# A change to a kernel

A Trainium2 kernel in raw Bass. Each change is traced through the code before it is run; then its result is given, and at the end why.

## The inputs

From the reference program:

~~~python
D_MODEL = 1024
BATCH = 1
SEQ = 256
DEPTH = 2
D_FF = 2816
GDN_HEADS = 8
GDN_DK = 128
GDN_DV = 128
CONV_K = 4
CHUNK = 64
MLA_HEADS = 8
Q_LORA = 384
KV_LORA = 256
QK_NOPE = 128
QK_ROPE = 64
V_HEAD = 128
ROPE_THETA = 10000.0
Q_BLOCK = 128
EPS = 1e-6
N_MOD = 9
GDN_QK = GDN_HEADS * GDN_DK
GDN_V = GDN_HEADS * GDN_DV
GDN_CONV_C = 2 * GDN_QK + GDN_V
MLA_QK = QK_NOPE + QK_ROPE
IN_SIZES = (GDN_CONV_C, GDN_V, GDN_HEADS, GDN_HEADS, Q_LORA, KV_LORA, QK_ROPE, D_MODEL, D_MODEL)
N_IN = GDN_CONV_C + GDN_V + 2 * GDN_HEADS + Q_LORA + KV_LORA + QK_ROPE + 2 * D_MODEL
MEM_LEN = 256
RMS_EPS = 1e-6
NEG_INF = -1e30
FOX_HEAD_DIM = 64
FOX_HEADS = (D_MODEL // 2) // FOX_HEAD_DIM
DIFF_QK_DIM = 64
DIFF_V_DIM = 2 * DIFF_QK_DIM
DIFF_HEADS = (D_MODEL // 2) // DIFF_V_DIM
ATTN_IN_WIDTH = 3 * FOX_HEADS * FOX_HEAD_DIM + FOX_HEADS + DIFF_HEADS * (4 * DIFF_QK_DIM + DIFF_V_DIM)
MLSTM_HEADS = 4
MLSTM_V_DIM = D_MODEL // MLSTM_HEADS
MLSTM_QK_DIM = MLSTM_V_DIM // 2
def setup_inputs(seed=0):
    out = dict(first_inputs(seed))
    for name, value in second_inputs(seed + 1).items():
        if name != "x":
            out[name + "_2"] = value
    return out
def setup_inputs(seed=0):
    import zlib
    import numpy as np
    out = dict(_drawn_inputs(seed))
    spreads = {}
    factors = {'mla_q_lat_gain': 7.07,
     'mla_kv_lat_gain': 3.098,
     'mla_q_norm': 7.186,
     'mla_k_norm': 7.267,
     'mix_norm_2': 4.035,
     'xattn_norm_2': 8.0,
     'mem_norm_2': 8.0,
     'ffn_norm_2': 4.45,
     'diff_lq2_2': 4.779,
     'diff_lk2_2': 8.0,
     'diff_subln_2': 7.915,
     'mlstm_b_i_2': 8.0,
     'mlstm_head_norm_2': 8.0,
     'ffn_conv_b_2': 4.237,
     'final_norm_2': 2.812}
    for name, (base, spread) in spreads.items():
        noise = np.random.default_rng([zlib.crc32(name.encode()), seed]).standard_normal(out[name].shape)
        drawn = base * np.exp(spread * noise) if base else spread * noise
        out[name] = __import__('jax').numpy.asarray(drawn.astype(out[name].dtype))
    for name, factor in factors.items():
        out[name] = (out[name] * factor).astype(out[name].dtype)
    return out
~~~

## The kernel

This version passes the check below. Parts that the changes do not touch are left out, as marked.

~~~python
from contextlib import ExitStack
import math
import numpy as np
import concourse.bass as bass
from concourse import mybir
F32 = mybir.dt.float32
I32 = mybir.dt.int32
ALU = mybir.AluOpType
ACT = mybir.ActivationFunctionType
AXX = mybir.AxisListType.X
P = 128
T = 256
D = 1024
KD = D // P
DEPTH = 2
DFF = 2816
NF = DFF // P
EPS = 1e-6
RING = 5
AHEAD = 3
TPS = 16
# ... lines 22 to 38 left out
SLABS_1 = 33 + 17 + 3 + 8 + 4 + 3 + 2 + 4 + 4 + 33
# ... lines 40 to 70 left out
def columns(table):
    at, out = 0, {}
# ... lines 73 to 82 left out
class Count:
    def __init__(self):
        self.seen = {n: 0 for n in EVENTS}
    def value(self, name, more=0):
        return self.seen[name] + more
    def next(self, name, n=1):
        self.seen[name] += n
        return self.seen[name]
def build(nc, wstream, astream, crow, xT, memT, pos, par1, par2, pars, const, outT):
    ctx = ExitStack()
    with ctx:
        def sb(name, shape, dt=F32):
            return ctx.enter_context(nc.sbuf_tensor(name, shape, dt))
        def sem(name):
            return ctx.enter_context(nc.semaphore(name))
        ring = sb("ring", [P, RING, TPS * P])
# ... lines 99 to 118 left out
        arena = sb("arena", [P, 26200])
        psum = ctx.enter_context(nc.psum_tensor("psum", [P, 8, 512], F32))
# ... lines 121 to 130 left out
        def L2(layer, name, j=0):
            a = C2[name][0] + j
            return p2[:, layer, a:a + 1]
        def S(name, j=0):
            a = CS[name][0] + j
            return psm[:, a:a + 1]
        def area(at, *shape):
            n = int(np.prod(shape))
            v = arena[:, at:at + n]
            if len(shape) == 1:
                return v
            names = "abcd"[:len(shape)]
            kw = {m: s for m, s in zip(names, shape)}
            return v.rearrange(f"p ({' '.join(names)}) -> p {' '.join(names)}", **kw)
# ... lines 145 to 152 stand in the diff
        lat = area(12288, 6, T)
        ba = area(13824, 2, T)
        TMP = 14336
# ... lines 156 to 183 left out
        LB = area(TMP + 6144, 2, 2, 2, T)
# ... lines 185 to 207 left out
        slab_used = sem("slab_used")
        bank_free = sem("bank_free")
        products_for_dve = sem("products_for_dve")
        products_for_act = sem("products_for_act")
        operands_of_dve = sem("operands_of_dve")
        inputs_for_act = sem("inputs_for_act")
        operands_of_act = sem("operands_of_act")
        functions_for_dve = sem("functions_for_dve")
        sems = dict(operands_of_act=operands_of_act, functions_for_dve=functions_for_dve, operands_of_dve=operands_of_dve, inputs_for_act=inputs_for_act)
        landed = [sem(f"slab_landed{s}") for s in range(RING)]
        ada_landed = [sem(f"ada_landed{s}") for s in range(AHEAD)]
        ada_used = sem("ada_used")
        head_landed = [sem(f"head_landed{b}") for b in range(HEAD)]
        cond_in = sem("cond_in")
        norm_inputs_in = sem("norm_inputs_in")
        squares_summed = sem("squares_summed")
        norm_summed = sem("norm_summed")
        memory_moved = sem("memory_moved")
        conv_done = sem("conv_done")
        silu_done = sem("silu_done")
        fill_moved = sem("fill_moved")
# ... lines 229 to 234 stand in the diff
        y_out = sem("y_out")
        fills_ready = sem("fills_ready")
        arena_free = sem("arena_free")
        result_ready = sem("result_ready")
        def col(at, b, n=1):
            return small[:, at + b:at + b + n]
# ... lines 241 to 275 left out
                return 6 if j < DH - 1 else 0
            return 6 + j % 2
        def memory_bank(kind, job):
# ... lines 279 to 285 stand in the diff
            for b in range(HEAD):
                if b == 1:
                    sp.dma_start(condb[:], crow.broadcast_to((P, D))).then_inc(cond_in, 16)
                    sp.dma_start(x[:], xT).then_inc(norm_inputs_in, 16)
                    sp.dma_start(kst[:], const).then_inc(norm_inputs_in, 16)
                sp.dma_start(ring[:, b // 2, b % 2 * D:(b % 2 + 1) * D], astream[b]).then_inc(head_landed[b], 16)
            for b in range(HEAD, HEAD + AHEAD):
                sp.dma_start(aring[:, b % AHEAD], astream[b]).then_inc(ada_landed[b % AHEAD], 16)
            for dst, src in ((p1[:], par1.rearrange("l p n -> p l n")), (psm[:], pars),
                             (p2[:], par2.rearrange("l p n -> p l n")), (posi, pos.broadcast_to((P, T)))):
                sp.dma_start(dst, src).then_inc(inputs_in, 16)
            b = HEAD + AHEAD
            for i in range(SLABS):
# ... lines 299 to 304 left out
                if i >= RING:
                    sp.wait_ge(slab_used, i - RING + 1)
                sp.dma_start(ring[:, i % RING], wstream[i]).then_inc(landed[i % RING], 16)
                while i == RING - 1 and b < HEAD_ALL + AHEAD:
# ... lines 309 to 314 left out
        @block.gpsimd
        def _(pool):
            nc.gpsimd.memset(epsc[:], EPS)
# ... lines 318 to 325 stand in the diff
            at = [0]
            def slab_wait(i):
                pe.wait_ge(landed[i % RING], 16 * (i // RING + 1))
            def tile_at(slot, t, n=P):
                return ring[:, slot, t * P:t * P + n]
            def fresh():
                pe.wait_ge(bank_free, cnt.value("bank_free"))
            def linear(nt, kt, rhs, event=None, tps=TPS, burst=False, after={}):
                fresh()
# ... lines 335 to 337 left out
                for n in range(nt):
                    if n % 2 == 0:
                        if job >= 3 and not burst:
                            pe.wait_ge(bank_free, cnt.value("bank_free", job - 2))
                        job += 1
                    out = psum[:, (job - 1) % 4, (n % 2) * T:(n % 2 + 1) * T]
                    for k in range(kt):
                        if event and n == 0:
                            pe.wait_ge(sems[event], cnt.next(event))
                        if t == 0:
                            slab_wait(at[0])
# ... lines 349 to 352 left out
                        if t == tps or left == 0:
                            mm.then_inc(slab_used, 1)
# ... lines 355 to 359 left out
            def pairs(rhs, event, after=None):
                cnt.seen[event] += KD
                for s in range(NF):
                    slot = at[0] % RING
                    slab_wait(at[0])
                    if s >= 3:
                        pe.wait_ge(bank_free, cnt.value("bank_free", s - 2))
                    elif s == 0:
                        fresh()
                    for n in range(2):
                        for k in range(KD):
                            if s == 0 and n == 0:
                                pe.wait_ge(sems[event], cnt.value(event, k + 1 - KD))
                            mm = pe.matmul(psum[:, s % 4, n * T:(n + 1) * T],
                                           lhsT=tile_at(slot, n * KD + k), rhs=rhs(k), start=k == 0,
                                           stop=k == KD - 1)
                    mm.then_inc(slab_used, 1)
                    at[0] += 1
# ... lines 378 to 383 stand in the diff
                    slab_wait(at[0])
                    if j >= 3:
                        pe.wait_ge(bank_free, cnt.value("bank_free", j - 2))
                    for t in range(2):
                        for k in range(KD):
                            mm = pe.matmul(psum[:, j % 4, t * T:(t + 1) * T],
                                           lhsT=lhs(k)[:, t * P:(t + 1) * P],
                                           rhs=ring[:, at[0] % RING, k * T:(k + 1) * T], start=k == 0,
                                           stop=k == KD - 1)
                    mm.then_inc(slab_used, 1)
                    at[0] += 1
                cnt.seen["bank_free"] += nslab
            def down():
                first = at[0]
                rounds = first_down.index(first)
                units = [(p, m) for p in range(KD // 2) for m in range(NF // 2)]
                for j in range(11):
                    slot = at[0] % RING
                    new = down_sums[:, j % 2]
# ... lines 403 to 408 stand in the diff
                    mine = units[4 * j:4 * j + 4]
                    for p in sorted({p for p, m in mine}):
                        b = 4 - 4 * (p % 2)
                        if p >= 2 and mine[0][0] < p or p >= 2 and mine[0][1] == 0:
                            pe.wait_ge(bank_free, cnt.value("bank_free", p - 1))
                        for name, (bk, c) in quarter_sums.items():
                            need = dict(M6=2, M5=2, M7=2, M3=3).get(name, 0)
                            if need and p == mine[0][0]:
                                pe.wait_ge(weights_summed, 34 * rounds + 3 * j + need + (j >= 2))
                            out = psum[:, b + bk, c * P:(c + 1) * P]
                            for u, (q, m) in enumerate(mine):
                                if q != p:
                                    continue
                                x1, x2 = hidden[:, 2 * m], hidden[:, 2 * m + 1]
                                t = down_tokens[:, m]
                                w, v = dict(M1=(tile_at(slot, u), x1[:, 0:P]),
                                            M2=(tile_at(slot, 4 + u), x2[:, 0:P]),
                                            M3=(new[:, 3, u], x2[:, P:T]),
                                            M4=(tile_at(slot, 12 + u), t[:, 3]),
# ... lines 428 to 434 stand in the diff
                                    mm = None
                    if mm is None:
                        assert j == 10
                        pe.drain().then_inc(slab_used, 1)
                    else:
                        mm.then_inc(slab_used, 1)
                    at[0] += 1
                cnt.seen["bank_free"] += KD // 2
# ... lines 443 to 447 left out
            def norm():
                pe.wait_ge(squares_summed, cnt.next("squares_summed"))
                pe.matmul(psum[:, 7, 0:T], lhsT=ones, rhs=sq[:, 0], start=True, stop=False)
                pe.wait_ge(operands_of_act, cnt.next("operands_of_act"))
# ... lines 452 to 462 left out
            def memory_filler():
                first, base = at[0], 8 * (at[0] > DEPTH * SLABS_1 + SLABS_2 // 2)
                done = [0]
                at[0] += 8
                def fill(kind, tiles):
                    for f in range(done[0], done[0] + tiles):
                        job, a, k = f // TPS, f // KD % 2, f % KD
                        slot = (first + job) % RING
                        if f % TPS == 0:
                            slab_wait(first + job)
# ... lines 473 to 491 left out
            def attention(kind, fill=None, tiles=()):
                units = heads_plan(kind)
                n = len(units)
                for i in range(n + 2):
# ... lines 496 to 515 left out
                    if 0 <= i - 2 < n:
# ... lines 517 to 519 left out
                        for d in range(len(u["v"][0])):
                            bk = value_bank(kind, j)
# ... lines 522 to 537 left out
            def mixer_filler(layer):
                done = [0]
                base = 16 * layer
# ... lines 541 to 556 left out
            def branch_filler(layer):
                first = at[0]
# ... lines 559 to 687 left out
            def mla(layer, fill):
# ... lines 689 to 704 left out
                mm.then_inc(slab_used, 1)
                cnt.seen["bank_free"] += 4
                for src, point in enumerate(("query_root", "key_root")):
                    fill(point)
                    pe.wait_ge(roots_read, 5 * layer + 3 + src)
# ... lines 710 to 726 left out
            def cross(layer):
                linear(8, KD, lambda k: h2[:, k], event="operands_of_dve", after={1: norm})
                fresh()
                attention("mem")
                linear(8, KD, lambda k: h[:, k])
                pairs(lambda k: h2[:, k], "operands_of_dve", after=norm)
                down()
            pe.wait_ge(norm_inputs_in, 32)
            pe.wait_ge(fills_ready, 1)
            for layer in range(DEPTH):
                if layer == 0:
# ... lines 738 to 744 stand in the diff
                linear(24, KD, lambda k: h[:, k], event="operands_of_act",
                       after={11: latent_norms, 13: decay_columns, 19: lambda: head_sums(4)})
                fill = mixer_filler(layer)
                at[0] += 11
                delta_rule(layer, fill)
                mla(layer, fill)
# ... lines 751 to 757 stand in the diff
            token_roots()
            tokens_out(4, lambda k: h[:, k])
            fresh()
# ... lines 761 to 795 left out
        def _(act):
# ... lines 797 to 800 left out
            def norm(kt, shift=None, dst=None, squared=False, std=std[:]):
# ... lines 802 to 811 left out
                if shift is not None:
                    for k in range(kt):
                        act.wait_ge(inputs_for_act, cnt.next("inputs_for_act"))
                        E(dst[:, k], dst[:, k], ACT.Identity, bias=shift(k)).then_inc(operands_of_act, 1)
            def memory_gain(layer):
# ... lines 817 to 819 left out
                last.then_inc(operands_of_act, 1)
            def memory_evacuator(layer):
                first = DEPTH * SLABS_1 + layer * (SLABS_2 // 2) + 9 + 4
                done = [0]
                def evacuate(kind, tiles):
                    before = done[0] // TPS
                    done[0] += tiles
                    for job in range(before, done[0] // TPS):
                        act.wait_ge(slab_used, first + job + 1)
                        bank = psum[:, memory_bank(kind, job)].rearrange("p (a t) -> p a t", a=2)
                        n = 2 * (job % 4)
                        dst = xk[:, n:n + 2] if job < 4 else xvm[:, :, n * P:n * P + T]
                        E(dst, bank, ACT.Identity).then_inc(memory_moved, 1)
                return evacuate
            def roots(nb, scale, dst, squares=None, first=0):
# ... lines 835 to 840 left out
                act.drain()
                E(dst, dst, ACT.Exp, scale=-0.5)
                act.drain()
                E(squares[:, 0:nb], dst, ACT.Square).then_inc(functions_for_dve, 1)
            rs8b = rs8.rearrange("p (b a) t -> p b (a t)", a=2)
            sq4b = sq[:].rearrange("p (b a) t -> p b (a t)", a=2)
            def in_place(dst, func, event="functions_for_dve", scale=1.0, bias=0.0):
                act.wait_ge(inputs_for_act, cnt.next("inputs_for_act"))
                E(dst, dst, func, scale=scale, bias=bias).then_inc(sems[event], 1)
            def swiglu_gate():
                for s in range(NF):
# ... lines 852 to 857 stand in the diff
                    return psum[:, b].rearrange("p (a t) -> p a t", a=2)
                def used(j):
                    act.wait_ge(slab_used, base + 33 + j + 1)
# ... lines 861 to 863 left out
                def silu(c):
                    n = (8, 0, 16)[c // 4] + 2 * (c % 4)
                    act.wait_ge(conv_done, 12 * layer + c + 1)
                    E(qkv[:, n:n + 2], qkv[:, n:n + 2], ACT.Silu).then_inc(silu_done, 1)
                moved = [0]
                def move(point):
                    for job in range(moved[0], filled(point) // TPS):
                        act.wait_ge(slab_used, fill_slab(layer, job) + 1)
# ... lines 872 to 875 left out
                        elif job < 8:
                            E(zg[:, n:n + 2], b, ACT.Silu).then_inc(fill_moved, 1)
# ... lines 878 to 882 left out
                E(ba[:, 1], b[:, 1], ACT.Identity, bias=C("dt")).then_inc(bank_free, 1)
                act.drain()
                E(sp, ba[:, 1], ACT.Abs)
                act.drain()
                E(sp, sp, ACT.Exp, scale=-1.0)
                act.drain()
                E(sp, sp, ACT.Ln, bias=1.0)
                E(ba[:, 0], ba[:, 0], ACT.Sigmoid)
                for j in range(1, 4):
                    E(lat[:, 2 * j - 2:2 * j], used(j), ACT.Identity).then_inc(bank_free, 1)
                act.drain().then_inc(functions_for_dve, 1)
# ... lines 894 to 949 left out
            def attention(kind, evacuate=None, tiles=()):
                units = heads_plan(kind)
                n = len(units)
                for i in range(n + 2):
                    if i < n:
                        b = i % 2
                        act.wait_ge(inputs_for_act, cnt.next("inputs_for_act"))
                        for m in range(len(units[i]["maps"])):
                            for t in range(2):
                                src = LB[:, b, m, t]
                                if kind == "mem":
                                    src = psum[:, b * 2, t * T:(t + 1) * T]
# ... lines 962 to 970 left out
                    if 0 <= i - 1 < n:
                        act.wait_ge(products_for_act, cnt.next("products_for_act"))
                        bp = (i - 1) % 2
                        if units[i - 1]["causal"]:
                            E(PT[:, bp, 0], psum[:, 4 + bp, 0:T], ACT.Identity)
                            E(PT[:, bp, 1, P:T], psum[:, 4 + bp, T + P:2 * T], ACT.Identity
                              ).then_inc(operands_of_act, 1)
                        else:
                            E(PT[:, bp].rearrange("p a t -> p (a t)"), psum[:, 4 + bp], ACT.Identity
                              ).then_inc(operands_of_act, 1)
            def softplus_tail(v, w):
                act.wait_ge(inputs_for_act, cnt.next("inputs_for_act"))
                E(w, v, ACT.Abs)
                act.drain()
                E(w, w, ACT.Exp, scale=-1.0)
                act.drain()
                E(w, w, ACT.Ln, bias=1.0).then_inc(functions_for_dve, 1)
            def conv_silu(n):
                for s in range(n):
                    act.wait_ge(inputs_for_act, cnt.next("inputs_for_act"))
                    E(qkv[:, 2 * s:2 * s + 2], qkv[:, 2 * s:2 * s + 2], ACT.Silu
                      ).then_inc(functions_for_dve, 1)
            def gelu_gates(layer):
                a = C2["cb"][0]
                for s in range(NF):
                    act.wait_ge(inputs_for_act, cnt.next("inputs_for_act"))
                    E(gate4[:, 0], gate4[:, 0], ACT.Gelu_apprx_tanh, bias=p2[:, layer, a + s:a + s + 1]
                      ).then_inc(functions_for_dve, 1)
# ... lines 999 to 1004 left out
            E(condb[:], condb[:], ACT.Silu).then_inc(functions_for_dve, 1)
            act.wait_ge(fills_ready, 1)
            for layer in range(DEPTH):
                norm(KD, lambda k: mods[:, k:k + 1], h, layer > 0)
                if layer == 0:
                    act.wait_ge(inputs_in, 64)
                    a = C1["a_neg"][0]
                    E(p1[:, :, a:a + 1], p1[:, :, a:a + 1], ACT.Exp)
# ... lines 1013 to 1024 stand in the diff
            memory_gain(0)
            softplus_tail(fr[:, 0], fr[:, 1])
            evacuate = memory_evacuator(0)
            attention("fox", evacuate, FILL_FOX)
            act.wait_ge(inputs_for_act, cnt.next("inputs_for_act"))
            E(col(LAM, 0, 2), col(LAM, 0, 2), ACT.Exp).then_inc(functions_for_dve, 1)
# ... lines 1031 to 1043 left out
        def _(dve):
            cnt = Count()
            V = nc.vector
            D = dve.drain
# ... lines 1048 to 1051 left out
            def inverse_root(r=None, m=None, rr=None, events=1):
                r = std[:] if r is None else r
                m = ms[:] if m is None else m
                if events:
                    dve.wait_ge(functions_for_dve, cnt.next("functions_for_dve", events))
# ... lines 1057 to 1076 left out
                           op1=ALU.mult).then_inc(sems["inputs_for_act" if shifted else "operands_of_dve"], 1)
# ... lines 1078 to 1086 left out
            def scale_memory():
                root_of_mean(KD * P, stdm, msm)
                TT(memx, memx, both(stdm, KD), ALU.mult).then_inc(inputs_for_act, 1)
# ... lines 1090 to 1094 left out
            def jobs(nt, kt, tps=TPS, per=2):
                for j in range((nt + per - 1) // per):
                    n = min(per, nt - per * j)
                    last = (per * j + n) * kt - 1
                    dve.wait_ge(slab_used, cnt.value("slab_used", last // tps + 1))
                    yield per * j, n, psum[:, j % 4, 0:n * T].rearrange("p (a t) -> p a t", a=n)
                cnt.seen["slab_used"] += (nt * kt + tps - 1) // tps
            def copy_out(nt, kt, dst, tps=TPS):
                for n0, n, b in jobs(nt, kt, tps):
                    V.tensor_copy(dst(n0, n), b).then_inc(bank_free, 1)
            def residual(nt_kt, gcol, turn=None, scaled_to=None, gain=None):
                D()
                for n0, n, b in jobs(KD, nt_kt):
# ... lines 1108 to 1113 left out
                    last.then_inc(bank_free, 1)
                    D().then_inc(inputs_for_act, 1)
# ... lines 1116 to 1120 left out
                    if n0 < KD - 2:
                        dve.wait_ge(functions_for_dve, cnt.next("functions_for_dve"))
                        if n0 > 0:
                            TT(sq[:, 0:2], sq[:, 0:2], sq[:, n0:n0 + 2], ALU.add)
                        if n0 == KD - 4:
# ... lines 1126 to 1134 stand in the diff
                TT(t[:, :, 1], v[:, :, 1, 1], t[:, :, 0], ALU.subtract)
                D()
                return TT(t[:, :, 3], t[:, :, 1], v[:, :, 1, 0], ALU.subtract)
            def weight_sums(first, j):
                i = first + j
                w = ring[:, i % RING].rearrange("p (a t) -> p a t", a=4)
                new = down_sums[:, j % 2].rearrange("p a u t -> p a (u t)")
                dve.wait_ge(landed[i % RING], 16 * (i // RING + 1))
                if j >= 2:
                    dve.wait_ge(slab_used, i - 1)
                TT(new[:, 0], w[:, 2], w[:, 3], ALU.add)
                TT(new[:, 1], w[:, 0], w[:, 2], ALU.subtract).then_inc(weights_summed, 1)
                D()
                TT(new[:, 2], new[:, 0], w[:, 0], ALU.subtract).then_inc(weights_summed, 1)
                D()
                TT(new[:, 3], w[:, 1], new[:, 2], ALU.subtract).then_inc(weights_summed, 1)
# ... lines 1151 to 1163 stand in the diff
                def add_to_x(n, v, last=False):
                    if gcol is None:
                        return TT(x[:, n], x[:, n], v, ALU.add)
                    return STT(out=x[:, n], in0=v, scalar=mulc[:, gcol + n:gcol + n + 1], in1=x[:, n], op0=ALU.mult,
                               op1=ALU.add)
                first = cnt.value("slab_used")
                for j in range(11):
                    if j + 2 < 11:
                        weight_sums(first, j + 2)
                    if j in (2, 5, 8, 10):
                        n0 = 2 * ((j - 1) // 3) if j < 10 else KD - 2
# ... lines 1175 to 1197 stand in the diff
                                TS(scaled_to[:, k], x[:, k], gain(k), None, ALU.mult).then_inc(operands_of_dve, 1)
                    if turn is not None:
                        ada_sums(turn + j)
                    if j in (2, 5, 8):
                        dve.wait_ge(functions_for_dve, cnt.next("functions_for_dve"))
# ... lines 1203 to 1221 left out
            def swiglu(turn):
                for s in range(NF):
                    dve.wait_ge(functions_for_dve, cnt.next("functions_for_dve"))
                    cnt.next("slab_used")
                    TT(hidden[:, s], gate4[:, s % 4], psum[:, s % 4, T:2 * T], ALU.mult).then_inc(bank_free, 1)
                    ada_sums(turn + s)
                    before_down(s, turn + NF)
# ... lines 1229 to 1246 left out
            def conv_taps(dst, src, taps):
                nt = len(taps)
                first = 4 - nt
# ... lines 1250 to 1269 left out
            def attention(kind, scale, evacuate=None, tiles=()):
                units = heads_plan(kind)
                n = len(units)
                def stage(i):
# ... lines 1274 to 1276 left out
                    for m in range(nm):
                        s = psum[:, b * 2 + m].rearrange("p (a t) -> p a t", a=2)
                        dst = LB[:, b, m]
# ... lines 1280 to 1341 left out
                for i in range(n + 2):
# ... lines 1343 to 1346 left out
                    if 0 <= i - 2 < n and units[i - 2]["out"]:
                        dve.wait_ge(products_for_dve, cnt.next("products_for_dve"))
                        j = i - 2
                        bk = value_bank(kind, j)
# ... lines 1351 to 1357 left out
            def branch_evacuator(layer):
                first, done = layer * SLABS_1 + 66, [0]
# ... lines 1360 to 1387 left out
            def mixer_inputs(layer):
                base = layer * SLABS_1
# ... lines 1390 to 1436 left out
            def delta_rule(layer):
# ... lines 1438 to 1445 left out
                def product():
                    dve.wait_ge(products_for_dve, cnt.next("products_for_dve"))
# ... lines 1448 to 1526 left out
            def mla(layer):
                base = layer * SLABS_1
# ... lines 1529 to 1607 left out
            def angles():
# ... lines 1609 to 1634 left out
                D().then_inc(inputs_for_act, 1)
            dve.wait_ge(functions_for_dve, cnt.next("functions_for_dve"))
# ... lines 1637 to 1642 left out
            for layer in range(DEPTH):
                base = layer * SLABS_1
                now[0] = layer
                modulation(layer, 0)
                norm(x, KD, lambda k: mulc[:, k:k + 1], h, squared=True)
# ... lines 1648 to 1654 stand in the diff
                down(24, turn=base + 22)
                norm(x, KD, lambda k: mulc[:, 8 + k:9 + k], h, squared=True)
                ada_sums(base + 33)
# ... lines 1658 to 1662 left out
                for n0, n, b in jobs(8, KD):
                    v = gates[:, 8 + n0:8 + n0 + n]
                    TT(v, v, b, ALU.mult)
                    D()
                    TT(v, v, gates[:, n0:n0 + n], ALU.add).then_inc(bank_free, 1)
                if layer == 1:
# ... lines 1669 to 1675 stand in the diff
                    down(40, scaled_to=h, gain=lambda k: L2(0, "mix", k))
                ada_sums(base + SLABS_1)
            V.memset(kz, 0.0)
# ... lines 1679 to 1681 left out
            for n0, n, b in jobs(17, KD):
                if n0 < 8:
                    TT(qa[:, n0:n0 + n], b, both(std[:]), ALU.mult).then_inc(bank_free, 1)
                elif n0 < 16:
# ... lines 1686 to 1689 left out
                    last.then_inc(bank_free, 1)
                else:
                    TT(fr[:, 0], b[:, 0], std[:], ALU.mult).then_inc(bank_free, 1)
# ... lines 1693 to 1698 left out
            D().then_inc(inputs_for_act, 1)
            token_roots()
            for n0, n, b in jobs(8, KD):
# ... lines 1702 to 1710 left out
                last.then_inc(bank_free, 1)
            dve.wait_ge(functions_for_dve, cnt.next("functions_for_dve"))
# ... lines 1713 to 1803 left out
def weight_tiles(w):
    w = np.asarray(w)
    k, n = w.shape
    full = -(-n // P) * P
    if full != n:
        w = np.concatenate([w, np.zeros((k, full - n), w.dtype)], 1)
    return w.reshape(k // P, P, full // P, P).transpose(2, 0, 1, 3)
def slabs_of(*parts, tps=TPS):
    tiles = np.concatenate([p.reshape(-1, P, P) for p in parts])
    n = -(-len(tiles) // tps)
    full = np.zeros((n, TPS, P, P), tiles.dtype)
    for s in range(n):
        part = tiles[s * tps:(s + 1) * tps]
        full[s, :len(part)] = part
# ... lines 1818 to 1823 stand in the diff
    units = t.reshape(n // 2, 2, k // 2, 2, P, P).transpose(0, 2, 1, 3, 4, 5).reshape(-1, 4, P, P)
    return slabs_of(units.reshape(-1, 4, 4, P, P).swapaxes(1, 2))
def token_slabs(w, per=T):
    w = np.asarray(w)
    k, n = w.shape
    return w.reshape(k // P, P, n // per, per).transpose(2, 1, 0, 3).reshape(n // per, P, k // P * per)
def cols(v):
    v = np.asarray(v).reshape(-1)
    return v.reshape(-1, P).T
def head_col(v):
    v = np.asarray(v).reshape(-1)
    return np.concatenate([v, np.zeros(P - len(v), v.dtype)])[:, None]
def lay_out(i):
    w, ada = [], []
# ... lines 1838 to 1844 stand in the diff
        qkv, z, b, a, ql, kl, kp, ga, gb = (win[:, at[n]:at[n + 1]] for n in range(9))
        q, k, v = (weight_tiles(qkv[:, n:n + 1024]) for n in (0, 1024, 2048))
        w.append(slabs_of(*[weight_tiles(t) for t in (b, a, ql, kl, np.concatenate([kp, kp], 1))], k, q))
        fills = slabs_of(v, *[weight_tiles(t) for t in (z, ga, gb)])
        qu = np.asarray(i["mla_w_q_up"][l]).reshape(384, MH, 192)
        w.append(fills[:11])
        w.append(slabs_of(weight_tiles(qu[:, :, :P].reshape(384, -1)), weight_tiles(qu[:, :, P:].reshape(384, -1)),
                          tps=12))
        ku = np.asarray(i["mla_w_kv_up"][l]).reshape(256, MH, 256)
        w.append(slabs_of(weight_tiles(ku[:, :, :P].reshape(256, -1))))
        w.append(fills[11:12])
        w.append(token_slabs(ku[:, :, P:].reshape(256, -1), per=1024))
        w.append(fills[12:])
# ... lines 1858 to 1864 stand in the diff
            cols(i["ada_b"][l]), cols(i["norm_ffn1"][l]), cols(i["norm_mix"][l]), cols(i["norm_ffn2"][l]),
            cols(i["gdn_conv"][l]), head_col(i["gdn_a_log"][l]), head_col(i["gdn_dt_bias"][l]),
            cols(i["gdn_out_gain"][l]), cols(i["mla_q_lat_gain"][l]), cols(i["mla_kv_lat_gain"][l]),
            cols(qn[:P]), cols(np.concatenate([qn[P:], qn[P:]])),
            cols(kn[:P]), cols(np.concatenate([kn[P:], kn[P:]]))], 1))
    for l in range(DEPTH):
        if l == 0:
            win = np.asarray(i["attn_w_in_2"][0])
            at = np.cumsum([0, 512, 512, 512, 8, 512, 512, 512])
# ... lines 1874 to 1877 left out
        else:
            win = np.asarray(i["mlstm_w_in_2"][0])
            at = np.cumsum([0, 1024, 1024, 4, 4, 1024])
# ... lines 1881 to 1906 left out
    return dict(wstream=stream, astream=np.concatenate(ada), crow=np.asarray(i["c"]).reshape(1, D), xT=act_layout(i["x"]), memT=act_layout(i["mem_2"]),
                pos=np.asarray(i["positions"]).reshape(1, T).astype(np.int32), par1=np.stack(par1),
                par2=np.stack(par2), pars=pars, const=constants())
# ... lines 1910 to 1943 left out
~~~

## The check

Each version is built for the chip and then run in the instruction-level simulator with its race detector on. The run must end, and the outputs must be finite and agree with the reference within bounds. A version can fail by a data race, a semaphore race, a deadlock, NaN or inf, wrong values, a read of memory that it has not written, or a refusal by the build. The simulator fills memory that was never written with NaN and refuses most reads of bytes that still belong to an earlier tile.

## Change 1, to the kernel above

~~~diff
--- before.py
+++ after.py
@@ -145,8 +145,10 @@
         hidden = area(0, NF, T)
         gate4 = area(6144, 4, T)
         down_sums = area(7168, 2, 4, 4, P)
-        quads = area(7168 + 4096, 8, P)
-        down_tokens = area(14336, NF // 2, 4, P)
+        quads = area(5632, 12, P)
+        up_sums = area(11264, 2, 4, 4, P)
+        down_tokens = area(15360, NF // 2, 4, P)
+        up_tokens = area(20992, 4, 4, P)
         qkv = area(0, 24, T)
         zg = area(6144, 8, T)
         gates = area(8192, 16, T)
@@ -229,6 +231,8 @@
         branch_moved = sem("branch_moved")
         roots_read = sem("roots_read")
         weights_summed = sem("weights_summed")
+        first_sums = sem("first_sums")
+        second_sums = sem("second_sums")
         freed = {}
         inputs_in = sem("inputs_in")
         mem_in = sem("mem_in")
@@ -279,7 +283,9 @@
             return 7 if kind == "diff" else 1 + 2 * (job % 2)
         first_down = [layer * SLABS_1 + n for layer in range(DEPTH) for n in (22, SLABS_1 - 11)]
         first_down += [DEPTH * SLABS_1 + (layer + 1) * (SLABS_2 // 2) - 11 for layer in range(DEPTH)]
-        quarter_sums = dict(M1=(0, 0), M2=(0, 1), M6=(0, 2), M5=(2, 0), M7=(2, 1), M3=(1, 0), M4=(3, 0))
+        quarter_sums = dict(M1=(0, 0), M2=(0, 2), M6=(0, 1), M5=(2, 0), M7=(2, 1), M3=(1, 0), M4=(3, 0))
+        up_banks = dict(M1=(0, 0), M2=(0, 2), M6=(0, 1), M5=(1, 1), M7=(1, 2), M3=(1, 0), M4=(0, 3))
+        quick_up = [SLABS_1, 2 * SLABS_1 - 33]
         block = ctx.enter_context(nc.Block())
         @block.sync
         def _(sp):
@@ -318,8 +324,20 @@
             nc.gpsimd.memset(zero8[:], 0.0)
             nc.gpsimd.memset(cbuf[:], 0.0)
             pool.drain().then_inc(fills_ready, 1)
+            def weight_sums(first, s):
+                i = first + s
+                w = ring[:, i % RING].rearrange("p (a t) -> p a t", a=4)
+                new = up_sums[:, s % 2].rearrange("p a u t -> p a (u t)")
+                pool.wait_ge(landed[i % RING], 16 * (i // RING + 1))
+                pool.wait_ge(slab_used, max(i - 1, first))
+                nc.gpsimd.tensor_tensor(new[:, 0], w[:, 2], w[:, 3], ALU.add)
+                nc.gpsimd.tensor_tensor(new[:, 1], w[:, 0], w[:, 2], ALU.subtract).then_inc(first_sums, 1)
+            for s in range(1, NF):
+                weight_sums(quick_up[0], s)
             pool.wait_ge(arena_free, 1)
             pool.dma_start(memx, memT).then_inc(mem_in, 16)
+            for s in range(1, NF):
+                weight_sums(quick_up[1], s)
         @block.tensor
         def _(pe):
             cnt = Count()
@@ -378,6 +396,47 @@
                     if s == 0 and after:
                         after()
                 cnt.seen["bank_free"] += NF
+            def quick_pairs(rhs, event):
+                cnt.seen[event] += KD
+                rounds = quick_up.index(at[0])
+                for s in range(NF):
+                    slot = at[0] % RING
+                    new = up_sums[:, s % 2]
+                    slab_wait(at[0])
+                    if s >= 4:
+                        pe.wait_ge(bank_free, cnt.value("bank_free", s - 3))
+                    elif s == 0:
+                        fresh()
+                    if s == 0:
+                        for n in range(2):
+                            for m in range(4):
+                                for a in range(2):
+                                    if n == 0:
+                                        pe.wait_ge(sems[event], cnt.value(event, 2 * m + a + 1 - KD))
+                                    mm = pe.matmul(psum[:, 0, n * T:(n + 1) * T],
+                                                   lhsT=tile_at(slot, 8 * n + 4 * a + m), rhs=rhs(2 * m + a),
+                                                   start=m + a == 0, stop=m == 3 and a == 1)
+                    else:
+                        for name, (bk, c) in up_banks.items():
+                            if name == "M6":
+                                pe.wait_ge(second_sums, 43 * rounds + (3 if s == 1 else 2 * s))
+                            if name == "M3":
+                                pe.wait_ge(second_sums, 43 * rounds + 2 * s + 1)
+                            out = psum[:, 2 * (s % 4) + bk, c * P:(c + 1) * P]
+                            for m in range(4):
+                                x1, x2, t = rhs(2 * m), rhs(2 * m + 1), up_tokens[:, m]
+                                w, v = dict(M1=(tile_at(slot, m), x1[:, 0:P]),
+                                            M2=(tile_at(slot, 4 + m), x2[:, 0:P]),
+                                            M3=(new[:, 3, m], x2[:, P:T]),
+                                            M4=(tile_at(slot, 12 + m), t[:, 3]),
+                                            M5=(new[:, 0, m], t[:, 0]),
+                                            M6=(new[:, 2, m], t[:, 1]),
+                                            M7=(new[:, 1, m], t[:, 2]))[name]
+                                mm = pe.matmul(out, lhsT=w, rhs=v, start=m == 0 and name in ("M1", "M5"),
+                                               stop=m == 3, skip_group_check=True)
+                    mm.then_inc(slab_used, 1)
+                    at[0] += 1
+                cnt.seen["bank_free"] += NF
             def tokens_out(nslab, lhs):
                 fresh()
                 for j in range(nslab):
@@ -403,6 +462,7 @@
                     slab_wait(at[0])
                     if j == 0:
                         pe.wait_ge(weights_summed, 34 * rounds + 1)
+                        pe.wait_ge(bank_free, cnt.value("bank_free", -2))
                     if j == 2:
                         fresh()
                         pe.wait_ge(weights_summed, 34 * rounds + 7)
@@ -428,7 +488,7 @@
                                             M5=(new[:, 0, u], t[:, 0]),
                                             M6=(new[:, 2, u], t[:, 1]),
                                             M7=(new[:, 1, u], t[:, 2]))[name]
-                                mm = pe.matmul(out, lhsT=w, rhs=v, start=m == 0 and c == 0, stop=m == NF // 2 - 1,
+                                mm = pe.matmul(out, lhsT=w, rhs=v, start=m == 0 and name in ("M1", "M5", "M3", "M4"), stop=m == NF // 2 - 1,
                                                skip_group_check=True)
                                 if m == NF // 2 - 1 and name in ("M6", "M7", "M3", "M4"):
                                     mm.then_inc(products_for_dve, 1)
@@ -738,7 +798,10 @@
                     norm_all(KD)
                 else:
                     norm()
-                pairs(lambda k: h[:, k], "operands_of_act")
+                if layer == 0:
+                    pairs(lambda k: h[:, k], "operands_of_act")
+                else:
+                    quick_pairs(lambda k: h[:, k], "operands_of_act")
                 down()
                 norm()
                 freed[layer] = cnt.value("bank_free")
@@ -751,7 +814,10 @@
                 linear(8, KD, lambda k: qn[:, k])
                 linear(8, KD, lambda k: gates[:, 8 + k])
                 norm()
-                pairs(lambda k: h[:, k], "operands_of_act")
+                if layer == 0:
+                    pairs(lambda k: h[:, k], "operands_of_act")
+                else:
+                    quick_pairs(lambda k: h[:, k], "operands_of_act")
                 down()
             assert at[0] == DEPTH * SLABS_1, at[0]
             linear(17, KD, lambda k: h[:, k], event="operands_of_dve", after={1: norm, 9: norm_memory})
@@ -852,6 +918,15 @@
                     act.wait_ge(slab_used, cnt.next("slab_used"))
                     E(gate4[:, s % 4], psum[:, s % 4, 0:T], ACT.Silu).then_inc(functions_for_dve, 1)
                 cnt.seen["slab_used"] += 11
+            def quick_swiglu_gate():
+                act.drain().then_inc(functions_for_dve, 1)
+                act.wait_ge(slab_used, cnt.next("slab_used"))
+                E(gate4[:, 0], psum[:, 0, 0:T], ACT.Silu).then_inc(functions_for_dve, 1)
+                for s in range(1, NF):
+                    act.wait_ge(inputs_for_act, cnt.next("inputs_for_act"))
+                    gate = quads[:, 4 + 4 * (s % 2):6 + 4 * (s % 2)]
+                    E(gate, gate, ACT.Silu).then_inc(functions_for_dve, 1)
+                cnt.seen["slab_used"] += NF - 1 + 11
             def mixer(layer):
                 base = layer * SLABS_1
                 def pair(b):
@@ -1013,12 +1088,12 @@
                     act.wait_ge(inputs_for_act, cnt.next("inputs_for_act"))
                     E(cosT[:], cosT[:], ACT.Sin)
                     E(sinT[:], sinT[:], ACT.Sin).then_inc(functions_for_dve, 1)
-                swiglu_gate()
+                swiglu_gate() if layer == 0 else quick_swiglu_gate()
                 norm(KD, lambda k: mods[:, 24 + k:25 + k], h, True)
                 now[0] = layer
                 mixer(layer)
                 norm(KD, lambda k: mods[:, 48 + k:49 + k], h, True)
-                swiglu_gate()
+                swiglu_gate() if layer == 0 else quick_swiglu_gate()
             norm(KD, squared=True)
             norm(KD, std=stdm)
             act.wait_ge(inputs_for_act, cnt.next("inputs_for_act"))
@@ -1126,9 +1201,9 @@
                             D()
                             TT(sq[:, 0], sq[:, 0], sq[:, 1], ALU.add).then_inc(squares_summed, 1)
                 D()
-            def token_sums(m, n):
-                v = hidden[:, 2 * m:2 * m + 2 * n].rearrange("p (m j) (l t) -> p m j l t", j=2, l=2)
-                t = down_tokens[:, m:m + n]
+            def token_sums(src, dst, m, n):
+                v = src[:, 2 * m:2 * m + 2 * n].rearrange("p (m j) (l t) -> p m j l t", j=2, l=2)
+                t = dst[:, m:m + n]
                 TT(t[:, :, 0], v[:, :, 0, 1], v[:, :, 0, 0], ALU.subtract)
                 TT(t[:, :, 2], v[:, :, 1, 1], v[:, :, 0, 1], ALU.subtract)
                 D()
@@ -1151,13 +1226,57 @@
             def before_down(s, first):
                 if s % 4 == 3:
                     D()
-                    token_sums(s // 2 - 1, 2)
+                    token_sums(hidden, down_tokens, s // 2 - 1, 2)
                 if s in (18, 20):
                     D()
                     weight_sums(first, s // 2 - 9)
                 if s == NF - 1:
                     D()
-                    token_sums(s // 2, 1).then_inc(weights_summed, 1)
+                    token_sums(hidden, down_tokens, s // 2, 1).then_inc(weights_summed, 1)
+            def add_products(c, low, middle, high, wait):
+                u2, u43, m1 = quads[:, 0:1], quads[:, 1:3], quads[:, 3:4]
+                V.tensor_copy(quads[:, 3], low[:, 0:P])
+                D()
+                TT(quads[:, 0:c + 1:c], m1.broadcast_to((P, 2, P)),
+                   low[:, P:3 * P].rearrange("p (a t) -> p a t", a=2), ALU.add)
+                D()
+                wait()
+                TT(u43, u2.broadcast_to((P, 2, P)), high, ALU.add)
+                D()
+                wait()
+                return TT(quads[:, c + 1:c + 4:2], u43, middle, ALU.add)
+            def quick_swiglu(first):
+                rounds = quick_up.index(first)
+                def second_weight_sums(s):
+                    w = ring[:, (first + s) % RING].rearrange("p (a t) -> p a t", a=4)
+                    new = up_sums[:, s % 2].rearrange("p a u t -> p a (u t)")
+                    dve.wait_ge(first_sums, 21 * rounds + s)
+                    TT(new[:, 2], new[:, 0], w[:, 0], ALU.subtract).then_inc(second_sums, 1)
+                    D()
+                    TT(new[:, 3], w[:, 1], new[:, 2], ALU.subtract).then_inc(second_sums, 1)
+                second_weight_sums(1)
+                dve.wait_ge(functions_for_dve, cnt.next("functions_for_dve"))
+                token_sums(h, up_tokens, 0, 4).then_inc(second_sums, 1)
+                for s in range(NF):
+                    if s == 0:
+                        cnt.next("slab_used")
+                        dve.wait_ge(functions_for_dve, cnt.next("functions_for_dve"))
+                        TT(hidden[:, 0], gate4[:, 0], psum[:, 0, T:2 * T], ALU.mult).then_inc(bank_free, 1)
+                        second_weight_sums(2)
+                        continue
+                    dve.wait_ge(slab_used, cnt.next("slab_used"))
+                    c, b = 4 + 4 * (s % 2), 2 * (s % 4)
+                    pb = psum[:, b + 1].rearrange("p (a t) -> p a t", a=4)
+                    D()
+                    add_products(c, psum[:, b], pb[:, 0:2], pb[:, 1:3], lambda: None).then_inc(inputs_for_act, 1)
+                    TT(quads[:, c + 2], quads[:, 2], psum[:, b, 3 * P:], ALU.subtract).then_inc(bank_free, 1)
+                    if s + 2 < NF:
+                        second_weight_sums(s + 2)
+                    dve.wait_ge(functions_for_dve, cnt.next("functions_for_dve"))
+                    TT(hidden[:, s].rearrange("p (a t) -> p a t", a=2), quads[:, c:c + 2], quads[:, c + 2:c + 4],
+                       ALU.mult)
+                    before_down(s, first + NF)
+                    D()
             def down(gcol, turn=None, scaled_to=None, gain=None):
                 def product():
                     dve.wait_ge(products_for_dve, cnt.next("products_for_dve"))
@@ -1175,23 +1294,14 @@
                         b = 4 - 4 * (n0 // 2 % 2)
                         product()
                         D()
-                        V.tensor_copy(quads[:, 7], psum[:, b, 0:P])
+                        add_products(4, psum[:, b], psum[:, b + 1:b + 3, 0:P],
+                                     psum[:, b + 2, 0:2 * P].rearrange("p (a t) -> p a t", a=2), product)
                         D()
-                        TT(quads[:, 0:5:4], quads[:, 7:8].broadcast_to((P, 2, P)),
-                           psum[:, b, P:3 * P].rearrange("p (a t) -> p a t", a=2), ALU.add)
+                        add_to_x(n0, quads[:, 4:6].rearrange("p a t -> p (a t)"))
+                        product()
+                        TT(quads[:, 6], quads[:, 2], psum[:, b + 3, 0:P], ALU.subtract).then_inc(bank_free, 1)
                         D()
-                        product()
-                        TT(quads[:, 5:7], quads[:, 4:5].broadcast_to((P, 2, P)),
-                           psum[:, b + 2, 0:2 * P].rearrange("p (a t) -> p a t", a=2), ALU.add)
-                        D()
-                        product()
-                        TT(quads[:, 1:4:2], quads[:, 5:7], psum[:, b + 1:b + 3, 0:P], ALU.add)
-                        D()
-                        add_to_x(n0, quads[:, 0:2].rearrange("p a t -> p (a t)"))
-                        product()
-                        TT(quads[:, 2], quads[:, 6], psum[:, b + 3, 0:P], ALU.subtract).then_inc(bank_free, 1)
-                        D()
-                        add_to_x(n0 + 1, quads[:, 2:4].rearrange("p a t -> p (a t)"))
+                        add_to_x(n0 + 1, quads[:, 6:8].rearrange("p a t -> p (a t)"))
                         D().then_inc(inputs_for_act, 1)
                         if scaled_to is not None:
                             for k in (n0, n0 + 1):
@@ -1648,7 +1758,10 @@
                 if layer == 0:
                     angles()
                     dve.wait_ge(functions_for_dve, cnt.next("functions_for_dve"))
-                swiglu(base)
+                if layer == 0:
+                    swiglu(base)
+                else:
+                    quick_swiglu(base)
                 gains(layer, 0)
                 modulation(layer, 1)
                 gains(layer, 1)
@@ -1669,7 +1782,10 @@
                     D().then_inc(arena_free, 1)
                 residual(KD, 32, turn=base + SLABS_1 - 37)
                 norm(x, KD, lambda k: mulc[:, 16 + k:17 + k], h, squared=True)
-                swiglu(base + SLABS_1 - 33)
+                if layer == 0:
+                    swiglu(base + SLABS_1 - 33)
+                else:
+                    quick_swiglu(base + SLABS_1 - 33)
                 if layer == 0:
                     down(40, turn=base + SLABS_1 - 11)
                 else:
@@ -1818,6 +1934,9 @@
     return full.transpose(0, 2, 1, 3).reshape(n, P, TPS * P)
 def pair_slabs(a, b):
     return slabs_of(np.stack([weight_tiles(a), weight_tiles(b)], 1))
+def quarter_pair_slabs(a, b):
+    t = np.stack([weight_tiles(a), weight_tiles(b)], 1)
+    return slabs_of(t.reshape(NF, 2, KD // 2, 2, P, P).swapaxes(2, 3))
 def quarter_slabs(w):
     t = weight_tiles(w)
     n, k = t.shape[:2]
@@ -1838,7 +1957,8 @@
     par1, par2 = [], []
     for l in range(DEPTH):
         ada.append(np.asarray(i["ada_w"][l]).T.reshape(ADA, P, D))
-        w.append(pair_slabs(i["ffn1_w1"][l], i["ffn1_w3"][l]))
+        up_slabs = quarter_pair_slabs if l == DEPTH - 1 else pair_slabs
+        w.append(up_slabs(i["ffn1_w1"][l], i["ffn1_w3"][l]))
         w.append(quarter_slabs(i["ffn1_w2"][l]))
         win = np.asarray(i["w_in"][l])
         at = np.cumsum([0, 3072, 1024, 8, 8, 384, 256, 64, 1024, 1024])
@@ -1858,7 +1978,7 @@
         w.append(slabs_of(weight_tiles(i["w_branch_a"][l])))
         w.append(slabs_of(weight_tiles(i["w_branch_b"][l])))
         w.append(slabs_of(weight_tiles(i["w_out"][l])))
-        w.append(pair_slabs(i["ffn2_w1"][l], i["ffn2_w3"][l]))
+        w.append(up_slabs(i["ffn2_w1"][l], i["ffn2_w3"][l]))
         w.append(quarter_slabs(i["ffn2_w2"][l]))
         qn, kn = np.asarray(i["mla_q_norm"][l]), np.asarray(i["mla_k_norm"][l])
         par1.append(np.concatenate([
~~~

### Trace

1. Hunks in order.
 - Arena: `quads` moves to 5632..7168 (12 tiles), new `up_sums` 11264..15360, `down_tokens` to 15360..20992, new `up_tokens` 20992..23040.
 - Semaphores `first_sums`, `second_sums`.
 - `quarter_sums` swaps M2 and M6 columns; `up_banks`, `quick_up` are new.
 - Pool: 21 `weight_sums` per round, two rounds, the second after the `memx` load.
 - PE: `quick_pairs`; `down` gains a `bank_free` wait at j=0 and a start rule by product name; layer 1 calls `quick_pairs`.
 - ACT: `quick_swiglu_gate`.
 - DVE: `token_sums` gets source and destination; `add_products`, `quick_swiglu`; `down` rewritten on `add_products`.
 - Host: `quarter_pair_slabs` for layer 1.

2. Arena. `hidden` is 22·256 = 5632 wide, so `quads` starts where it ends. `quads[:, 4:12]` is 6144..7168, exactly `gate4`. `down_sums` is 7168..11264, and `up_tokens` ends at 23040 of 26200. Does the `gate4` overlap hurt? In layer 1 `gate4[:, 0]` (tiles 4, 5) is read by DVE at s=0; s=1 uses c=8 and s=2 uses c=4, later on the same queue with a drain between. In the other layers `down` writes tiles 4..7 after the last `hidden` product. It closes. `up_sums` covers `gates[:, 12:16]`, which PE reads in the last linear before FFN2; the pool waits `slab_used >= first` at s=1, after those reads. The addresses of `memx` are in lines left out.

3. Host layout. `t.reshape(NF, 2, KD // 2, 2, P, P).swapaxes(2, 3)` puts tile (output j, parity a, m) at 8j+4a+m. The s=0 branch uses `8 * n + 4 * a + m` with `rhs(2 * m + a)`. For the others, `w[:, 0..3]` are A11, A12, A21, A22 as `weight_sums` and M1, M2, M4 expect. Correct.

4. Pool. Slab i=first+s waits `slab_used >= max(i-1, first)`. At s=3 that is first+2, so PE has finished s=0 and s=1, and slot 1 of `up_sums` is free. The operands are all SBUF, legal for GpSimd. The increment is on the second instruction. Does it cover `new[:, 0]`? The Trainium skill's GPSIMD page says each core starts instruction N+1 after its own share of N, so completion on all cores covers N also. `new[:, 1]` reads only the ring, so the page's warning about one Pool instruction reading another's output does not apply. Ring slot i cannot be reloaded before PE finishes slab i, which needs `second_sums` and through it `first_sums`.

5. Counts. `second_sums` per round: s=1 gives 1 and 2, the tokens give 3, s=2 gives 4 and 5, s=21 gives 42 and 43. PE waits 3 for M6 at s=1, 2s otherwise, and 2s+1 for M3. They match, and 43 per round is right. `first_sums` gives 21 per round. `functions_for_dve` in a quick round: ACT posts 1+1+21 and DVE takes 1+1+21. `inputs_for_act`: 21 posted, 21 waited. For progress, DVE at s asks for the sums of s+2, whose pool wait is PE finishing s, already waited; PE at s+1 needs sums made at trip s-1. There is no cycle.

6. Banks. s=0 uses bank 0, s=1 banks 2 and 3, s=3 banks 6 and 7, s=4 banks 0 and 1 after `bank_free` +1. s=21 uses 2 and 3, s=20 uses 0 and 1, s=19 uses 6 and 7. `down` j=0 and j=1 write banks 4..7 for p=0; `cnt.value("bank_free", -2)` means s=19 has been freed, and p=1 begins at unit 11, in j=2, after `fresh()`. Bank 7 from `norm` is read before h exists, and s=0 waits for h. The start flags: M1 clears bank b before M2, M6 and M4; M5 clears b+1 before M7 and M3. In `down`, M1 comes first in its bank, M5 precedes M7, and M3 and M4 have their own banks. Correct.

7. Arithmetic. Bank b is [M1, M6, M2, M4]. `quads[:, 0:c+1:c]` gives tile 0 = M1+M6 and tile c = M1+M2. `u43` gives tile 1 = U2+M5 and tile 2 = U2+M7. Tiles c+1 and c+3 add M3 and M5. Tile c+2 is tile 2 minus M4. The removed lines formed the same four sums. Each DVE instruction has one PSUM input, as the PSUM page demands.

8. DVE ordering in `quick_swiglu`. The kernel usually places a `D()` between a DVE write and a DVE read of the same bytes; for example, the old `down` had one between `TT(quads[:, 2], ...)` and `add_to_x`. The Trainium skill's VectorE page warns that a DVE instruction's built-in flush does not make a same-engine read-after-write safe, so an ordering point is needed. Trip s=1 (c=8):
 - `TT(quads[:, c + 2], quads[:, 2], psum[:, b, 3 * P:], ALU.subtract).then_inc(bank_free, 1)` writes tile 10.
 - `if s + 2 < NF: second_weight_sums(s + 2)` runs TT, `D()`, TT.
 - wait on `functions_for_dve`.
 - TT into `hidden`, reading `quads[:, c + 2:c + 4]`, tiles 10 and 11.
 The read is ordered only by the `D()` inside `second_weight_sums(3)`.

9. Does that `D()` exist on every trip? At s=19, 21 < 22, so yes. At s=20, 22 < 22 is false, so there is none; at s=21 likewise. At s=20 (c=4) the queue holds the TT writing tile 6, a semaphore wait, then the TT reading tiles 6 and 7. Could the wait order them? `functions_for_dve` comes from ACT's Silu, released by `inputs_for_act`, posted by the last TT of `add_products`, which stands before the tile 6 write. Silu touches only tiles 4 and 5. The write's own increment is `bank_free`, which DVE does not wait on here; PE's waits on it do not lead back to this Silu. Nothing orders the read after the write. The trailing `D()` comes after the read. Tile 7 is covered by the Silu chain; tile 6 is not.

10. Remaining places. `down` keeps a `D()` after the tile 6 write before its use, and one after `add_products`. At s=0 the hidden product reads `gate4` through ACT's event. `token_sums(h, ...)` follows ACT's drain. `before_down` at s=18 drains before its sums; slab first+22 needs only s=17 used. `quads[:, 2]`, read for tile c+2, has a `D()` after its write inside `add_products`. All close.

11. Weighing. Banks, counts and algebra hold. The missing order at s=20 and s=21 is in the program on every schedule: the write of `quads[:, c + 2]` and its read by the hidden product have no drain between them, and the wait between them does not depend on the write. It is met first in FFN1 of layer 1. Should the ACT round trip always cover the latency, the values would be right, but a race detector looks for an order, not for timing. The unseen address of `memx` is a lesser risk. The forecast is a data race on `quads`.

Verdict before the run: it fails with a data race (chance of passing: 10 in 100).

### Result

The version failed with a data race.

~~~text
RaceCondition: Single-core race (core 0)
READ(arena) without proper synchronization with prior op WRITE(arena) which is DVE instruction #1049, but this READ is only synchronized with DVE instructions through #1048.
Prior Instruction I-14207 : DVE TensorTensor out=[dt.float32@arena_set+6400:[[26200, 128], [1, 128]]] in=[dt.float32@arena_set+5888:[[26200, 128], [1, 128]], dt.float32@psum_set+384:[[4096, 128], [1, 128]]] op=AluOpType.subtract  update:S[bank_free]++1
Current Instruction I-14209 : DVE TensorTensor wait:S[functions_for_dve]>=106 out=[dt.float32@arena_set+5120:[[26200, 128], [1, 256]]] in=[dt.float32@arena_set+6144:[[26200, 128], [1, 256]], dt.float32@arena_set+6400:[[26200, 128], [1, 256]]] op=AluOpType.mult 
~~~

## Trying a fix

Step 9 of the trace found this fault. The message's write at arena 6400 is tile 6 of `quads`, and instruction I-14209 writes 5120, `hidden[:, 20]`, so this is trip s=20. A drain is owed wherever `second_weight_sums(s + 2)` is skipped, which includes s=21.

~~~diff
--- before.py
+++ after.py
@@ -1273,4 +1273,6 @@
                     if s + 2 < NF:
                         second_weight_sums(s + 2)
+                    else:
+                        D()
                     dve.wait_ge(functions_for_dve, cnt.next("functions_for_dve"))
                     TT(hidden[:, s].rearrange("p (a t) -> p a t", a=2), quads[:, c:c + 2], quads[:, c + 2:c + 4],
~~~

The new branch drains DVE at s=20 and s=21 between the write of `quads[:, c + 2]` and the `hidden` product; earlier trips already have the drain inside `second_weight_sums`. It changes no count and waits on no semaphore, so it cannot deadlock. What remains is what the first stop hid: `down` after a quick round, the second quick round on Pool, and the left-out address of `memx` against the moved `down_tokens` and `up_tokens`. Chance of passing: 77 in 100.

The patched version passed the check.

The run bears out the drain as the cure for the reported race, and the check found no further fault once both drains were in; the patched version was not run on a chip. The patch cures the fault and adds order only on the two trips that lacked it. It gives up no part of the change; on those trips DVE drains before it waits for ACT. The branch at s=21 was not tested apart from the one at s=20.

## Why change 1 failed

The VectorE page gives the rule that a same-engine read-after-write is not made safe by the built-in flush and needs an ordering point. A wait on ACT is one only if ACT's event depends on the write having completed. Up to s=19 the `D()` inside `second_weight_sums` protected the product. Whether a chip would read stale values is not settled: the page measures consecutive ops with no semaphore, while here a wait on ACT lies between, and its delay may cover the write.

The trace in hindsight. The forecast was right, and step 9 decided it: "At s=20, 22 < 22 is false, so there is none", followed by the observation that the Silu chain starts before the tile 6 write. Recounts agree: 43 `second_sums` and 21 `first_sums` per round, and 20 frees meaning s=19 freed. Step 2 left the address of `memx` open because it stands in a left-out line; the patched version leaves that part unchanged and passes the check. The s=21 trip had the same missing order, which the message does not name; the added branch covers it too.

To carry over. When a drain that orders a same-engine write before its read sits inside a helper called under a loop condition, run the last trips where the condition is false and see what is left, and check whether any event that is waited for before the read depends on the write having completed.
